# A change to a kernel

A Trainium2 kernel in raw Bass. Each change is traced through the code before it is run; then its result is given, and at the end why.

## The inputs

From the reference program:

~~~python
D_MODEL = 1024
BATCH = 1
SEQ = 256
DEPTH = 1
HEAD_DIM = 64
DIFF_WIDTH = D_MODEL // 2
DIFF_V_DIM = 2 * HEAD_DIM
N_DIFF_HEADS = DIFF_WIDTH // DIFF_V_DIM
MOBA_WIDTH = D_MODEL - DIFF_WIDTH
N_MOBA_HEADS = MOBA_WIDTH // HEAD_DIM
MIX_WIDTH = DIFF_WIDTH + MOBA_WIDTH
DQ_COLS = N_DIFF_HEADS * 2 * HEAD_DIM
DK_COLS = N_DIFF_HEADS * 2 * HEAD_DIM
DV_COLS = N_DIFF_HEADS * DIFF_V_DIM
MQ_COLS = N_MOBA_HEADS * HEAD_DIM
MK_COLS = N_MOBA_HEADS * HEAD_DIM
MV_COLS = N_MOBA_HEADS * HEAD_DIM
IN_WIDTH = DQ_COLS + DK_COLS + DV_COLS + MQ_COLS + MK_COLS + MV_COLS
Q_BLOCK = 128
MOBA_Q_BLOCK = 64
MOBA_BLOCK = 256
MOBA_TOPK = 3
N_BUCKETS = 32
MAX_DISTANCE = 128
N_BIAS_HEADS = N_DIFF_HEADS + N_MOBA_HEADS
N_GROUPS = 4
EXPERTS_PER_GROUP = 8
N_EXPERTS = N_GROUPS * EXPERTS_PER_GROUP
EXPERT_TOPK = 2
EXPERT_FF = D_MODEL // 2
EPS = 1e-6
NEG = -1e30
kernel_name = "hymba_diff_moba_hmoe_block"
_drawn_inputs = setup_inputs
def setup_inputs(seed: int = 0) -> dict:
    key = jax.random.key(seed)
    ks = jax.random.split(key, 24)
    f32 = jnp.float32
    nrm = lambda k, shape, s: jax.random.normal(k, shape, f32) * s
    gain = lambda k, shape: 1.0 + 0.05 * jax.random.normal(k, shape, f32)
    d = D_MODEL
    return {
        "x": nrm(ks[0], (BATCH, SEQ, d), 1.0),
        "c": nrm(ks[1], (BATCH, d), 1.0),
        "w_ada": nrm(ks[2], (DEPTH, d, 6 * d), 0.5 * d ** -0.5),
        "b_ada": nrm(ks[3], (DEPTH, 6 * d), 0.01),
        "pre_mix_gain": gain(ks[4], (DEPTH, d)),
        "post_mix_gain": gain(ks[5], (DEPTH, d)),
        "pre_ffn_gain": gain(ks[6], (DEPTH, d)),
        "post_ffn_gain": gain(ks[7], (DEPTH, d)),
        "w_in": nrm(ks[8], (DEPTH, d, IN_WIDTH), d ** -0.5),
        "lambda_q1": nrm(ks[9], (DEPTH, HEAD_DIM), 0.1),
        "lambda_k1": nrm(ks[10], (DEPTH, HEAD_DIM), 0.1),
        "lambda_q2": nrm(ks[11], (DEPTH, HEAD_DIM), 0.1),
        "lambda_k2": nrm(ks[12], (DEPTH, HEAD_DIM), 0.1),
        "diff_head_gain": gain(ks[13], (DEPTH, DIFF_V_DIM)),
        "w_out": nrm(ks[14], (DEPTH, MIX_WIDTH, d), MIX_WIDTH ** -0.5),
        "rel_bias": nrm(ks[15], (N_BUCKETS, N_BIAS_HEADS), 0.5),
        "w_group": nrm(ks[16], (DEPTH, d, N_GROUPS), d ** -0.5),
        "b_group": nrm(ks[17], (DEPTH, N_GROUPS), 0.01),
        "w_expert": nrm(ks[18], (DEPTH, d, N_EXPERTS), d ** -0.5),
        "b_expert": nrm(ks[19], (DEPTH, N_EXPERTS), 0.01),
        "w_gate": nrm(ks[20], (DEPTH, N_EXPERTS, d, EXPERT_FF), d ** -0.5),
        "w_up": nrm(ks[21], (DEPTH, N_EXPERTS, d, EXPERT_FF), d ** -0.5),
        "w_down": nrm(ks[22], (DEPTH, N_EXPERTS, EXPERT_FF, d), EXPERT_FF ** -0.5),
    }
def setup_inputs(seed=0):
    import zlib
    import numpy as np
    out = dict(_drawn_inputs(seed))
    spreads = {}
    factors = {'post_ffn_gain': 4.15,
     'lambda_q1': 8.0,
     'lambda_k1': 2.767,
     'b_group': 3.262,
     'b_expert': 2.959}
    for name, (base, spread) in spreads.items():
        noise = np.random.default_rng([zlib.crc32(name.encode()), seed]).standard_normal(out[name].shape)
        drawn = base * np.exp(spread * noise) if base else spread * noise
        out[name] = jnp.asarray(drawn.astype(out[name].dtype))
    for name, factor in factors.items():
        out[name] = (out[name] * factor).astype(out[name].dtype)
    return out
~~~

## The kernel

This version passes the check below. Parts that the changes do not touch are left out, as marked.

~~~python
import math
from contextlib import ExitStack
import concourse.bass as bass
from concourse import mybir
P = 128
SEQ, D = 256, 1024
TT = SEQ // P
DC = D // P
HEAD = 64
N_DIFF, N_MOBA = 4, 8
N_BIAS = N_DIFF + N_MOBA
PAIRS = N_DIFF + N_MOBA // 2
N_BUCKETS, MAX_DISTANCE = 32, 128
N_GROUPS, PER_GROUP = 4, 8
N_EXPERTS = N_GROUPS * PER_GROUP
FF = D // 2
# ... lines 17 to 24 left out
SLOTS = 64
# ... lines 26 to 32 left out
        units += ada2[:n]
        ada2 = ada2[n:]
    return units + [("wout", u, 0) for u in range(4)]
# ... lines 36 to 42 stand in the diff
    return n // RING + 1
def buckets():
    exact = N_BUCKETS // 2
# ... lines 46 to 57 left out
def build(nc, x, c, w_ada, b_ada, pre_mix_gain, post_mix_gain, pre_ffn_gain, post_ffn_gain, w_in,
# ... lines 59 to 63 left out
    with ctx:
        def sb(name, shape, dt=f32, at=ctx):
            return at.enter_context(nc.sbuf_tensor(name, shape, dt))
        def sem(name):
            return ctx.enter_context(nc.semaphore(name))
        W, WL = [], []
# ... lines 70 to 75 left out
        G2 = sb("G2", [P, D])
        ident = sb("ident", [P, P])
        ones = sb("ones", [P, P])
        ident16 = sb("ident16", [P, P], bf16)
        stack2 = sb("stack2", [P, SLOTS])
        before = sb("before", [P, P])
        slot_no = sb("slot_no", [P, 2 * SLOTS])
        num32 = sb("num32", [P, TT, N_EXPERTS])
        cT = sb("cT", [P, DC])
        cS = sb("cS", [P, DC])
# ... lines 86 to 90 left out
        LE = N_EXPERTS + 1
        PG = sb("PG", [P, LE, 2, TT])
# ... lines 93 to 96 left out
        rt = sb("rt", [P, 10, TT, N_EXPERTS])
# ... lines 98 to 100 left out
        MOD = sb("MOD", [P, 5 * D], at=early)
        MODG = sb("MODG", [P, D], at=early)
        gain = sb("gain", [P, 3, D], at=early)
        qkT = sb("qkT", [P, 16, SEQ], at=early)
        toe = sb("toe", [P, N_BIAS, SEQ], at=early)
        S = sb("S", [P, 2, 2, 3 * P], at=early)
        PT = sb("PT", [P, 2, 3 * P], at=early)
# ... lines 108 to 113 stand in the diff
        diag = MOD[:, D:2 * D].rearrange("p (n q) -> p n q", n=N_DIFF * TT)
        WH = sb("WH", [P, SPLITS, UW], f32r)
        H3 = sb("H3", [P, 3, TT, D], bf16)
        XT = sb("XT", [P, DC, 2, SLOTS], f32r)
        GU = sb("GU", [P, 2 * FF])
        SG = sb("SG", [P, FC * SLOTS])
# ... lines 120 to 124 left out
        OG = sb("OG", [P, 2, TT, 2 * SLOTS])
        ST = sb("ST", [P, 2, SEQ], f32r)
        gcol = sb("gcol", [P, 2])
        junk = W[0][:, 0:D]
        PS = ctx.enter_context(nc.psum_tensor("PS", [P, 8, 512], f32))
        OUT = PS[:, 0:4, :].rearrange("p (t n) f -> p t (n f)", t=TT)
# ... lines 131 to 137 stand in the diff
        mod_zero, rest_zero, consts, table_set, pool_step = (sem(n) for n in ("mod_zero", "rest_zero", "consts", "table_set", "pool_step"))
        c_silu, toe_mm, toe_ready, mod_mm, mod_row = (sem(n) for n in ("c_silu", "toe_mm", "toe_ready", "mod_mm", "mod_row"))
        stat_sq, stat_std, stat_inv = sem("stat_sq"), sem("stat_std"), sem("stat_inv")
        h_ready, hT_mm, hT_ready = sem("h_ready"), sem("hT_mm"), sem("hT_ready")
        proj_ready, lam_sum, lam_exp, lam_ready = (sem(n) for n in ("proj_ready", "lam_sum", "lam_exp", "lam_ready"))
        score_mm, score_read, negmax, exp_ready, prob_ready = (sem(n) for n in ("score_mm", "score_read", "negmax", "exp_ready", "prob_ready"))
        pt_mm, pt_ready, pv_mm, y_ready = (sem(n) for n in ("pt_mm", "pt_ready", "pv_mm", "y_ready"))
        sq_mm, rms_ready, inv_rms, diag_ready, rms_mm, ydiff_ready = (
            sem(n) for n in ("sq_mm", "rms_ready", "inv_rms", "diag_ready", "rms_mm", "ydiff_ready"))
        out_mm, x2_ready, logit_mm, dve_step = (sem(n) for n in ("out_mm", "x2_ready", "logit_mm", "dve_step"))
        group_sub, group_exp, pair_sub, pair_exp = (sem(n) for n in ("group_sub", "group_exp", "pair_sub", "pair_exp"))
        routed, pos_mm, placed = (sem(n) for n in ("routed", "pos_mm", "placed"))
        hi_ready, lo_ready, split_used = sem("hi_ready"), sem("lo_ready"), sem("split_used")
        onehot_ready, prep_mm, gather_mm, scatT_ready, xt_ready = (
            sem(n) for n in ("onehot_ready", "prep_mm", "gather_mm", "scatT_ready", "xt_ready"))
        gu_read, gt_mm, silu_ready, hid_step, hid_ready = (
            sem(n) for n in ("gu_read", "gt_mm", "silu_ready", "hid_step", "hid_ready"))
        zero_ready, xh_ready, part_ready, rest_ready, h3_ready = (
# ... lines 156 to 161 stand in the diff
        def value_bank(g):
            return 6 + g % 2 if g < N_DIFF else 6
        def output_chunk(g):
            return g if g < N_DIFF else 4 + g
        def by_pairs(eng, pair):
            pair(0)
            with eng.Fori(1, N_EXPERTS // 2) as i:
                pair(i)
        def all_passes(eng, one_pass):
# ... lines 171 to 177 stand in the diff
        def units_before(i, odd, p, u):
            return i * (2 * UPE) + (UPE * odd + u + N_EXPERTS * UPE * p)
        def turn_in_pass(i, odd):
            return odd if isinstance(i, int) else 2
        def ring_slot(odd, u):
            return slot_of(BASE + UPE * odd + u)
# ... lines 184 to 191 left out
        def _(sp):
            def load(n, source):
                k = source.shape[1]
# ... lines 195 to 201 stand in the diff
                else:
                    sp.wait_ge(out_mm, TT)
            for n, (kind, a, b) in enumerate(UNITS):
                if n >= RING:
                    wait_reader(n - RING)
                elif n >= AHEAD:
                    sp.wait_ge(unit_in[n - AHEAD], 16)
# ... lines 209 to 214 left out
            def stream(p):
                first = 32 * p * UPE
                for u in range(2 * UPE):
                    if p == 0:
                        wait_reader(BASE + u - RING)
                    else:
                        sp.wait_ge(split_used, first + u + 1 - RING)
                    load(BASE + first + u, unit_source(u // UPE, u % UPE))
                with sp.Fori(1, N_EXPERTS // 2) as i:
                    for u in range(2 * UPE):
                        sp.wait_ge(split_used, i * (2 * UPE) + (first + u + 1 - RING))
                        load(BASE + u, unit_source(i * 2 + u // UPE, u % UPE))
            stream(0)
# ... lines 228 to 234 stand in the diff
                sp.wait_ge(final_row, t + 1)
                sp.dma_start(out_v[:, t, :], Hn[:, t, :]).then_inc(stored, 16)
            sp.wait_ge(stored, 16 * TT)
        @block.gpsimd
        def _(pool):
            nc.gpsimd.memset(ones[:], 1.0).then_inc(pool_step, 1)
            nc.gpsimd.memset(epsb[:], EPS).then_inc(consts, 1)
            pool.wait_ge(pool_step, 1)
            nc.gpsimd.affine_select(out=ident[:], in_=ones[:], compare_op=ALU.is_equal, fill=0.0, base=0,
                                    pattern=[[-1, P]], channel_multiplier=1).then_inc(consts, 1)
            nc.gpsimd.affine_select(out=flip[:], in_=ones[:], compare_op=ALU.is_equal, fill=0.0, base=1 - P,
                                    pattern=[[1, P]], channel_multiplier=1).then_inc(consts, 1)
            nc.gpsimd.affine_select(out=before[:], in_=ones[:], compare_op=ALU.is_gt, fill=0.0, base=0,
                                    pattern=[[1, P]], channel_multiplier=-1).then_inc(consts, 1)
            nc.gpsimd.iota(slot_no[:], pattern=[[0, 2], [1, SLOTS]], base=0, channel_multiplier=0,
                           allow_small_or_imprecise_dtypes=True).then_inc(consts, 1)
            nc.gpsimd.iota(num32[:], pattern=[[0, TT], [1, N_EXPERTS]], base=-64, channel_multiplier=0,
                           allow_small_or_imprecise_dtypes=True).then_inc(consts, 1)
            nc.gpsimd.memset(MOD[:, 2 * D:5 * D], 0.0).then_inc(rest_zero, 1)
            nc.gpsimd.memset(MODG[:], 0.0).then_inc(rest_zero, 1)
            nc.gpsimd.memset(line[:], NEG).then_inc(pool_step, 1)
            pool.wait_ge(pool_step, 2)
            pool.wait_ge(tab_in, 16)
            spread = buckets()
            for lo, hi, b in spread:
                nc.gpsimd.tensor_scalar(line[:, 255 - hi:256 - lo], ones[0:N_BIAS, 0:1].to_broadcast([N_BIAS, hi - lo + 1]),
                                        tabT[:, b:b + 1], None, ALU.mult).then_inc(table_set, 1)
# ... lines 262 to 269 stand in the diff
            n = N_DIFF * TT
# ... lines 271 to 276 stand in the diff
                pool.wait_ge(cur_ready, m)
                if not isinstance(n, int) or n:
                    pool.wait_ge(onehot_ready, n * (2 * TT))
# ... lines 280 to 303 left out
        def _(act):
            def broadcast(row, n):
                return bass.AP(row.tensor, row.offset, [[0, P], [1, n]])
            with nc.allow_non_contiguous_dma(reason="small columns"):
# ... lines 308 to 316 left out
                act.dma_start(MOD[0:1, 2 * D:5 * D], b_ada[:, 2 * D:5 * D]).then_inc(ada_b_rest, 16)
                act.dma_start(MODG[0:1, :], b_ada[:, 5 * D:6 * D]).then_inc(ada_b_rest, 16)
            def root_mean(n, source, squares):
                nc.scalar.activation(squares, source, ACT.Square, accum_out=st[:, n:n + 1]).then_inc(stat_sq, 1)
                act.wait_ge(stat_sq, n + 1)
                nc.scalar.activation(st[:, n:n + 1], st[:, n:n + 1], ACT.Sqrt, bias=epsb[:], scale=1.0 / D).then_inc(stat_std, 1)
            act.wait_ge(x_in, 16)
# ... lines 324 to 330 stand in the diff
                nc.scalar.copy(hT[:, 4 * (g % 2):4 * (g % 2) + 4, (g // 2) * P:(g // 2 + 1) * P],
                               PS[:, 4 + g, :].rearrange("p (k t) -> p k t", k=4)).then_inc(hT_ready, 1)
            def projection(half):
                b, h = half // 2, half % 2
                act.wait_ge(win_used, half + 1)
                bank = PS[:, projection_bank(b, h), :]
                if b in (2, 5):
                    nc.scalar.copy(Hn[:, h, (b // 3) * 512:(b // 3) * 512 + 512], bank).then_inc(proj_ready, 1)
# ... lines 339 to 345 left out
            def exps(g):
                act.wait_ge(negmax, 2 * (g + 1))
                for m in range(2):
                    for t, cols in ((0, slice(0, P)), (1, slice(P, 3 * P))):
                        col = 16 + 8 * (g % 2) + 2 * t + m
                        nc.scalar.activation(S[:, g % 2, m, cols], S[:, g % 2, m, cols], ACT.Exp,
                                             bias=st[:, col:col + 1],
# ... lines 353 to 399 left out
            for g in range(N_DIFF, PAIRS):
                transposed(g)
                if g + 1 < PAIRS:
                    exps(g + 1)
                if g == 4:
# ... lines 405 to 413 stand in the diff
                root_mean(2 + t, OUT[:, t, :], Hn[:, t, :])
            for t in range(TT):
# ... lines 416 to 486 left out
        def _(dve):
            steps = [0]
            def link(ins):
                steps[0] += 1
                ins.then_inc(dve_step, 1)
                dve.wait_ge(dve_step, steps[0])
            def ada(n):
                _, a, k = ADA_ORDER[n]
                at = UNIT_AT[ADA_ORDER[n]]
                dve.wait_ge(unit_in[slot_of(at)], 16 * uses_of(at))
                if n:
                    dve.wait_ge(ada_used, n)
                if a < 2:
                    m = MOD[:, a * UW:(a + 1) * UW]
                    nc.vector.scalar_tensor_tensor(m, W[slot_of(at)][:, :], cS[:, k:k + 1], m,
                                                   ALU.mult, ALU.add).then_inc(ada_used, 1)
                else:
                    link(nc.vector.scalar_tensor_tensor(MOD[:, 4 * D:5 * D], W[slot_of(at)][:, 0:D], cS[:, k:k + 1],
                                                        MOD[:, 4 * D:5 * D], ALU.mult, ALU.add))
                    nc.vector.scalar_tensor_tensor(MODG[:], W[slot_of(at)][:, D:2 * D], cS[:, k:k + 1],
# ... lines 507 to 514 stand in the diff
                nc.vector.reciprocal(st[:, 48 + n:49 + n], st[:, n:n + 1]).then_inc(stat_inv, 1)
            def modulate(t, scale, shift, n):
                dve.wait_ge(stat_inv, n + 1)
                link(nc.vector.scalar_tensor_tensor(Hn[:, t, :], X[:, t, :], st[:, 48 + n:49 + n], scale, ALU.mult, ALU.mult))
                nc.vector.tensor_tensor(Hn[:, t, :], Hn[:, t, :], shift, ALU.add).then_inc(h_ready, 1)
# ... lines 520 to 533 stand in the diff
            nc.vector.tensor_reduce(st[:, 8:10], lams[:, 0:2, :], AX.X, ALU.add).then_inc(lam_sum, 1)
            dve.wait_ge(lam_exp, 1)
            link(nc.vector.tensor_tensor(st[:, 12:13], st[:, 11:12], st[:, 10:11], ALU.subtract))
            link(nc.vector.tensor_scalar(st[:, 13:14], st[:, 12:13], -LAMBDA_INIT, None, ALU.add))
# ... lines 538 to 540 left out
            def scores(g):
# ... lines 542 to 545 left out
                for t, cols, j in ((0, slice(0, P), slice(P, 2 * P)), (1, slice(P, 3 * P), slice(0, 2 * P))):
                    if g < N_DIFF:
                        bias = toe[:, g:g + 1, j].to_broadcast([P, 2, j.stop - j.start])
                    else:
                        h = N_DIFF + 2 * (g - N_DIFF)
                        bias = toe[:, h:h + 2, j]
# ... lines 552 to 556 left out
            def probabilities(g):
                dve.wait_ge(exp_ready, 4 * (g + 1))
                s0 = 16 + 8 * (g % 2)
                inv = 32 + 4 * (g % 2)
                link(nc.vector.reciprocal(st[:, inv:inv + 4], st[:, s0 + 4:s0 + 8]))
                if g < N_DIFF:
                    for t in range(2):
                        link(nc.vector.tensor_tensor(st[:, 40 + t:41 + t], st[:, inv + 2 * t + 1:inv + 2 * t + 2], st[:, 13:14], ALU.mult))
                for t, cols in ((0, slice(0, P)), (1, slice(P, 3 * P))):
                    for m in range(2):
                        e = S[:, g % 2, m, cols]
                        r = st[:, inv + 2 * t + m:inv + 2 * t + m + 1]
                        if g < N_DIFF and m == 1:
                            r = st[:, 40 + t:41 + t]
                        ins = nc.vector.tensor_scalar(e, e, r, None, ALU.mult)
                        if g >= N_DIFF:
                            ins.then_inc(prob_ready, 1)
                        elif m == 1:
                            link(ins)
                    if g < N_DIFF:
# ... lines 577 to 620 stand in the diff
            for t in range(TT):
                dve.wait_ge(hT_mm, 4 + 2 * (t + 1))
                dve.wait_ge(part_ready, t + 1)
                nc.vector.tensor_tensor(Hn[:, t, :], Hn[:, t, :], H3[:, 0, t, :], ALU.subtract).then_inc(rest_ready, 1)
# ... lines 625 to 631 stand in the diff
            g4 = lambda k: rt[:, k, :, 0:N_GROUPS]
            def spread(v, n):
                return v.rearrange("p (t o) -> p t o", o=1).to_broadcast([P, TT, n])
            def first_of(vals, most, k, n):
                a, b = rt[:, k, :, 0:n], rt[:, k + 1, :, 0:n]
# ... lines 637 to 643 left out
            gm, gw, m1, m2, d, t1 = (st[:, a:a + 2] for a in (32, 34, 36, 38, 44, 40))
# ... lines 645 to 648 left out
            link(nc.vector.tensor_tensor(R[4].rearrange("p t (g j) -> p t g j", g=N_GROUPS),
                                         E.rearrange("p t (g j) -> p t g j", g=N_GROUPS),
                                         g4(3).rearrange("p t (g o) -> p t g o", o=1).to_broadcast([P, TT, N_GROUPS, PER_GROUP]),
                                         ALU.add))
            link(nc.vector.tensor_reduce(m1, R[4], AX.X, ALU.max))
            o1 = first_of(R[4], m1, 5, N_EXPERTS)
            link(nc.vector.scalar_tensor_tensor(R[7], o1, 3.0 * NEG, R[4], ALU.mult, ALU.add))
            link(nc.vector.tensor_reduce(m2, R[7], AX.X, ALU.max))
# ... lines 657 to 662 stand in the diff
            link(nc.vector.tensor_scalar(t1, d, 1.0, None, ALU.add))
            link(nc.vector.reciprocal(t1, t1))
            link(nc.vector.tensor_tensor(t1, t1, gw, ALU.mult))
            link(nc.vector.tensor_tensor(d, d, t1, ALU.mult))
            link(nc.vector.tensor_tensor(R[6], o1, spread(t1, N_EXPERTS), ALU.mult))
            link(nc.vector.tensor_tensor(R[9], o2, spread(d, N_EXPERTS), ALU.mult))
# ... lines 669 to 685 stand in the diff
                    nc.vector.tensor_tensor(WL[ring_slot(odd, u)][:], W[ring_slot(odd, u)][:],
                                            WH[:, (UPE * odd + u) % SPLITS, :].bitcast(f32), ALU.subtract).then_inc(lo_ready, 1)
                def output_low(buf, done):
                    dve.wait_ge(yh_ready, done)
                    nc.vector.scalar_tensor_tensor(YL[:], PS[:, 2:4, :].rearrange("p b f -> p (b f)"), gcol[:, buf:buf + 1],
                                                   YH[:].bitcast(f32), ALU.mult, ALU.subtract).then_inc(yl_ready, 1)
# ... lines 692 to 727 left out
        def _(pe):
            def arrived(unit):
                at = UNIT_AT[unit]
                pe.wait_ge(unit_in[slot_of(at)], 16 * uses_of(at))
            pe.wait_ge(consts, 6)
            def sum_rows(parts, first_bank):
                for b, part in enumerate(parts):
                    last = nc.tensor.matmul(PS[:, first_bank + b, :], ones[:], part, start=True, stop=True)
# ... lines 736 to 743 stand in the diff
                    for half in range(2):
                        for k in range(4):
                            last = nc.tensor.transpose(PS[:, bank + 2 * t + half, k * P:(k + 1) * P],
                                                       Hn[:, t, (4 * half + k) * P:(4 * half + k + 1) * P], ident[:])
                        last.then_inc(hT_mm, 1)
            transpose_h(0, 4)
            pe.wait_ge(hT_ready, 4)
            def projection(b, half):
# ... lines 752 to 757 left out
                if b in (2, 5):
                    for k in range(DC):
                        last = nc.tensor.matmul(PS[:, bank, :], hT[:, k, half * P:(half + 1) * P], w[k],
                                                start=(k == 0), stop=(k == DC - 1))
                else:
                    for s in range(2):
                        c0 = (2 * half + s) * P
                        for k in range(DC):
                            last = nc.tensor.matmul(PS[:, bank, s * SEQ:(s + 1) * SEQ], w[k][:, c0:c0 + P], hT[:, k, :],
# ... lines 767 to 775 left out
            def score(g):
# ... lines 777 to 783 left out
                for t in range(TT):
                    for m in range(2):
                        half = slice(64 * m, 64 * m + 64)
                        last = nc.tensor.matmul(PS[:, 2 + m, (0 if t == 0 else P):(P if t == 0 else 3 * P)],
# ... lines 788 to 790 left out
            def transpose_probabilities(g):
# ... lines 792 to 794 left out
                for m in range(1 if g < N_DIFF else 2):
                    for n in range(3):
                        last = nc.tensor.transpose(PS[:, 4 + m, n * P:(n + 1) * P], S[:, g % 2, m, n * P:(n + 1) * P], ident[:])
                last.then_inc(pt_mm, 1)
            def weigh_values(g):
# ... lines 800 to 813 left out
                        jobs.append((m, slice(64 * m, 64 * m + 64), Hn[:, 0, c0:c0 + HEAD], Hn[:, 1, c0:c0 + HEAD]))
                for m, rows, v0, v1 in jobs:
                    nc.tensor.matmul(PS[rows, bank, 0:SEQ], v0, PT[:, m, 0:SEQ], start=True, stop=False)
# ... lines 817 to 823 stand in the diff
                    pe.wait_ge(mod_row, a - 1)
                sum_rows([MODG[:, 0:512], MODG[:, 512:1024]] if a == 5 else mod_parts(a), 0)
# ... lines 826 to 856 left out
            for n in range(N_DIFF * TT):
                last = nc.tensor.matmul(PS[:, 7, n:n + 1], sq[:, n * P:(n + 1) * P], ones[:, 0:1], start=True, stop=True)
# ... lines 859 to 873 left out
            def project_out(t, rows, begin, end):
                for k in rows:
                    arrived(("wout", k // 2, 0))
                    for half in range(2):
                        wo = W[slot_of(UNIT_AT["wout", k // 2, 0])][:, (k % 2) * D + half * 512:(k % 2) * D + half * 512 + 512]
                        last = nc.tensor.matmul(PS[:, 2 * t + half, :], qkT[:, output_chunk(k), t * P:(t + 1) * P], wo,
# ... lines 880 to 893 left out
            pe.wait_ge(zero_ready, 1)
# ... lines 895 to 897 left out
            for t in range(TT):
                lg = PS[:, 0, t * 36:(t + 1) * 36]
                for k in range(DC):
                    nc.tensor.matmul(lg, hT[:, k, t * P:(t + 1) * P], wr[:, k, :], start=(k == 0), stop=False)
# ... lines 902 to 908 stand in the diff
            nc.tensor.matmul(PS[:, 1, E:2 * E], before[:], m1, start=False, stop=True)
            nc.tensor.matmul(PS[:, 1, 2 * E:3 * E], ones[:], m0, start=True, stop=False)
            nc.tensor.matmul(PS[:, 1, 2 * E:3 * E], ones[:], m1, start=False, stop=True).then_inc(pos_mm, 1)
            pe.wait_ge(placed, 1)
            pe.wait_ge(h3_ready, TT)
            def one_pass(p):
                def gather(n, buf, turn):
# ... lines 916 to 918 left out
                    for k in range(DC):
                        for t in range(TT):
                            for part in range(3):
                                last = nc.tensor.matmul(PS[:, 2, k * SLOTS:(k + 1) * SLOTS], H3[:, part, t, k * P:(k + 1) * P],
# ... lines 923 to 925 left out
                def transpose_gate_up(n):
                    pe.wait_ge(gu_read, n + 1)
                    for q in range(2 * FC):
                        last = nc.tensor.matmul(PS[:, 0, q * SLOTS:(q + 1) * SLOTS], GU[:, q * P:(q + 1) * P], stack2[:],
                                                start=True, stop=True)
                    last.then_inc(gt_mm, 1)
                def prepare(buf):
                    for t in range(TT):
                        nc.tensor.transpose(PS[:, 1, :].bitcast(bf16)[:, t * P:(t + 1) * P], OH[:, buf, t, :], ident16[:])
                    for t in range(TT):
                        last = nc.tensor.matmul(PS[:, 1, SEQ:SEQ + 1], OG[:, buf, t, :], ones[:, 0:1],
                                                start=(t == 0), stop=(t == TT - 1))
                    last.then_inc(prep_mm, 1)
                def scatter(n, buf):
                    pe.wait_ge(yl_ready, n + 1)
                    for t in range(TT):
                        for half in range(2):
                            for y in (YH, YL):
                                last = nc.tensor.matmul(PS[:, 4 + 2 * t + half, :], ST[:, buf, t * P:(t + 1) * P],
# ... lines 945 to 947 left out
                def unit(n, at, outs):
                    for high in (True, False):
                        pe.wait_ge(hi_ready if high else lo_ready, n + 1)
                        w = WH[:, at % SPLITS, :] if high else WL[ring_slot(0, at)][:]
                        for q in range(4):
                            bank, lhsT, begin, end = outs(q, high)
                            last = nc.tensor.matmul(PS[:, bank, :], lhsT, w[:, q * 512:(q + 1) * 512],
                                                    start=begin, stop=end)
                    last.then_inc(split_used, 1)
                def gate_up(n, odd):
                    pe.wait_ge(xt_ready, n + 1)
                    pe.wait_ge(scatT_ready, n * 2 + 2)
                    for u in range(4):
                        def into(q, high):
# ... lines 962 to 1013 left out
~~~

## The check

Each version is built for the chip and then run in the instruction-level simulator with its race detector on. The run must end, and the outputs must be finite and agree with the reference within bounds. A version can fail by a data race, a semaphore race, a deadlock, NaN or inf, wrong values, a read of memory that it has not written, or a refusal by the build. The simulator fills memory that was never written with NaN and refuses most reads of bytes that still belong to an earlier tile.

## Change 1, to the kernel above

~~~diff
--- before.py
+++ after.py
@@ -36,7 +36,10 @@
 UNITS = prologue_units()
 BASE = len(UNITS)
 UNIT_AT = {u: n for n, u in enumerate(UNITS)}
-ADA_ORDER = [u for u in UNITS if u[0] == "ada"]
+def on_tensor(unit):
+    return unit[0] == "ada" and unit[1] == 0 and unit[2] % 2 == 1
+ADA_ORDER = [u for u in UNITS if u[0] == "ada" and not on_tensor(u)]
+FIRST_ADA = DC // 2
 def slot_of(n):
     return n % RING
 def uses_of(n):
@@ -108,6 +111,7 @@
         tabT = sb("tabT", [N_BIAS, N_BUCKETS], at=early)
         line = sb("line", [N_BIAS, 3 * P], at=early)
         flip = sb("flip", [P, P], at=early)
+        cSb = PT[:].rearrange("p m n -> p (m n)")[:, 256:768].rearrange("p (k m) -> p k m", m=P)
         lams = PT[:, 0, 0:4 * HEAD].rearrange("p (n d) -> p n d", n=4)
         early.close()
         sq = MOD[:, 0:D]
@@ -131,7 +135,7 @@
         ACC = PS[:, 4:8, :].rearrange("p (t n) f -> p t (n f)", t=TT)
         line_dram = nc.dram_tensor("line_dram", [N_BIAS, 3 * P], f32).ap()
         unit_in = [sem(f"unit_in{s}") for s in range(RING)]
-        ada_used, win_used = sem("ada_used"), sem("win_used")
+        ada_used, ada_mm, win_used, cs_ready = sem("ada_used"), sem("ada_mm"), sem("win_used"), sem("cs_ready")
         c_in, x_in, ada_b_in, ada_b_rest, pre_gain_in, gain_in, tab_in, lam_in = (
             sem(n) for n in ("c_in", "x_in", "ada_b_in", "ada_b_rest", "pre_gain_in", "gain_in", "tab_in", "lam_in"))
         router_in, hgain_in, line_out, toe_in = (sem(n) for n in ("router_in", "hgain_in", "line_out", "toe_in"))
@@ -156,6 +160,7 @@
             sem(n) for n in ("zero_ready", "xh_ready", "part_ready", "rest_ready", "h3_ready"))
         yh_ready, yl_ready, scat_mm = sem("yh_ready"), sem("yl_ready"), sem("scat_mm")
         cur_ready, pass_shift, final_row, stored = sem("cur_ready"), sem("pass_shift"), sem("final_row"), sem("stored")
+        gained = sem("gained")
         block = ctx.enter_context(nc.Block())
         def projection_bank(b, half):
             return 2 * (b % 2) + half if b < 3 else half
@@ -171,7 +176,7 @@
             one_pass(0)
             most = eng.value_load(maxcnt[0:1, 0:1], min_val=0, max_val=SEQ)
             for p in range(1, PASSES):
-                with eng.If(most > SLOTS * p):
+                with eng.If(most > 16 * p):
                     one_pass(p)
         def experts_before(i, odd, p):
             return i * 2 + (odd + N_EXPERTS * p)
@@ -195,7 +200,9 @@
                 sp.dma_start(W[slot_of(n)][:].rearrange("p (k f) -> p k f", k=k), source).then_inc(unit_in[slot_of(n)], 16)
             def wait_reader(n):
                 kind, a, b = UNITS[n]
-                if kind == "ada":
+                if on_tensor(UNITS[n]):
+                    sp.wait_ge(ada_mm, b // 2 + 1)
+                elif kind == "ada":
                     sp.wait_ge(ada_used, ADA_ORDER.index(UNITS[n]) + 1)
                 elif kind == "win":
                     sp.wait_ge(win_used, 2 * (a + 1))
@@ -228,7 +235,7 @@
             sp.wait_ge(placed, 1)
             most = sp.value_load(maxcnt[0:1, 0:1], min_val=0, max_val=SEQ)
             for p in range(1, PASSES):
-                with sp.If(most > SLOTS * p):
+                with sp.If(most > 16 * p):
                     stream(p)
             out_v = out[0].rearrange("(t p) d -> p t d", p=P)
             for t in range(TT):
@@ -262,8 +269,12 @@
             pool.wait_ge(table_set, len(spread))
             pool.dma_start(line_dram, line[:]).then_inc(line_out, 16)
             pool.wait_ge(line_out, 16)
+            pool.wait_ge(unit_in[DC - 1], 16)
             pool.dma_start(toe[:], bass.AP(line_dram.tensor, 0, [[1, P], [3 * P, N_BIAS], [1, SEQ]])).then_inc(toe_in, 16)
-            pool.wait_ge(consts, 2)
+            pool.wait_ge(consts, 6)
+            nc.gpsimd.memset(slot_no[:, 16:64], 1000.0).then_inc(pool_step, 1)
+            nc.gpsimd.memset(slot_no[:, 80:128], 1000.0).then_inc(pool_step, 1)
+            pool.wait_ge(pool_step, 4)
             nc.gpsimd.tensor_copy(ident16[:], ident[:]).then_inc(consts, 1)
             nc.gpsimd.tensor_tensor(stack2[:], ident[:, 0:SLOTS], ident[:, SLOTS:P], ALU.add).then_inc(consts, 1)
             pool.wait_ge(inv_rms, 1)
@@ -271,6 +282,13 @@
             nc.gpsimd.tensor_tensor(diag, ident[:].rearrange("p (o q) -> p o q", o=1).to_broadcast([P, n, P]),
                                     st[:, 56:56 + n].rearrange("p (n o) -> p n o", o=1).to_broadcast([P, n, P]),
                                     ALU.mult).then_inc(diag_ready, 1)
+            pool.wait_ge(gain_in, 48)
+            pool.wait_ge(mod_row, 2)
+            nc.gpsimd.tensor_tensor(MOD[:, 2 * D:3 * D], MOD[:, 2 * D:3 * D], gain[:, 1, :], ALU.mult).then_inc(gained, 1)
+            pool.wait_ge(mod_row, 4)
+            nc.gpsimd.tensor_tensor(MOD[:, 4 * D:5 * D], MOD[:, 4 * D:5 * D], gain[:, 2, :], ALU.mult).then_inc(gained, 1)
+            pool.wait_ge(mod_row, 5)
+            nc.gpsimd.tensor_tensor(G2[:], G2[:], MODG[:], ALU.mult).then_inc(gained, 1)
             def column(e, buf):
                 nc.gpsimd.tensor_copy(cur[:, buf, :, :], PG[:, bass.ds(e, 1), :, :].rearrange("p e a t -> p (e a) t")).then_inc(cur_ready, 1)
             def prepare(e, buf, m, n):
@@ -324,7 +342,7 @@
             act.wait_ge(consts, 1)
             for t in range(TT):
                 root_mean(t, X[:, t, :], Hn[:, t, :])
-            act.wait_ge(mod_mm, 1)
+            act.wait_ge(ada_mm, DC // 2)
             nc.scalar.copy(MOD[:, 0:D], PS[:, 0:2, :].rearrange("p b f -> p (b f)")).then_inc(mod_row, 1)
             for g in range(4):
                 act.wait_ge(hT_mm, g + 1)
@@ -405,9 +423,14 @@
                     act.wait_ge(sq_mm, 1)
                     nc.scalar.activation(st[:, 56:64], PS[:, 7, 0:N_DIFF * TT], ACT.Sqrt, bias=epsb[:],
                                          scale=1.0 / (2 * HEAD)).then_inc(rms_ready, 1)
-                if g == 5:
-                    act.wait_ge(mod_mm, 3)
-                    nc.scalar.copy(MOD[:, 3 * D:4 * D], PS[:, 0:2, :].rearrange("p b f -> p (b f)")).then_inc(mod_row, 1)
+                part = g - 2
+                act.wait_ge(mod_mm, part - 1)
+                into = MODG[:] if part == 5 else MOD[:, part * D:(part + 1) * D]
+                if part == 4:
+                    nc.scalar.activation(into, PS[:, 0:2, :].rearrange("p b f -> p (b f)"), ACT.Identity,
+                                         bias=ones[:, 0:1]).then_inc(mod_row, 1)
+                else:
+                    nc.scalar.copy(into, PS[:, 0:2, :].rearrange("p b f -> p (b f)")).then_inc(mod_row, 1)
                 outputs(g)
             for t in range(TT):
                 act.wait_ge(out_mm, t + 1)
@@ -507,8 +530,9 @@
                                                    MODG[:], ALU.mult, ALU.add).then_inc(ada_used, 1)
             nc.vector.memset(MOD[:, 0:2 * D], 0.0).then_inc(mod_zero, 1)
             dve.wait_ge(c_silu, 1)
+            nc.vector.tensor_copy(cSb, cS[:].rearrange("p (k two) -> p k two", two=2)[:, :, 1:2].to_broadcast([P, DC // 2, P])).then_inc(cs_ready, 1)
             dve.wait_ge(ada_b_in, 16)
-            for n in range(DC):
+            for n in range(FIRST_ADA):
                 ada(n)
             def inverse(n):
                 dve.wait_ge(stat_std, n + 1)
@@ -520,14 +544,14 @@
             inverse(0)
             inverse(1)
             dve.wait_ge(pre_gain_in, 16)
-            dve.wait_ge(mod_mm, 1)
+            dve.wait_ge(ada_mm, DC // 2)
             link(nc.vector.scalar_tensor_tensor(MOD[:, D:2 * D], PS[:, 2:4, :].rearrange("p b f -> p (b f)"), 1.0, gain[:, 0, :],
                                                 ALU.add, ALU.mult))
             dve.wait_ge(mod_row, 1)
             for t in range(TT):
                 modulate(t, MOD[:, D:2 * D], MOD[:, 0:D], t)
             dve.wait_ge(ada_b_rest, 32)
-            for n in range(DC, 17):
+            for n in range(FIRST_ADA, FIRST_ADA + 9):
                 ada(n)
             dve.wait_ge(lam_in, 64)
             link(nc.vector.tensor_tensor(lams[:, 0:2, :], lams[:, 0:2, :], lams[:, 2:4, :], ALU.mult))
@@ -577,44 +601,37 @@
                         nc.vector.tensor_tensor(S[:, g % 2, 0, cols], S[:, g % 2, 0, cols], S[:, g % 2, 1, cols],
                                                 ALU.add).then_inc(prob_ready, 2)
             scores(0)
-            ada(17)
+            ada(FIRST_ADA + 9)
             probabilities(0)
             for g in range(1, 5):
                 if g == 1:
-                    ada(18)
+                    ada(FIRST_ADA + 10)
                 scores(g)
-                ada(18 + g)
+                ada(FIRST_ADA + 10 + g)
                 probabilities(g)
             scores(5)
+            ada(FIRST_ADA + 15)
+            probabilities(5)
             dve.wait_ge(rms_ready, 1)
             nc.vector.reciprocal(st[:, 56:64], st[:, 56:64]).then_inc(inv_rms, 1)
-            dve.wait_ge(gain_in, 48)
-            dve.wait_ge(mod_mm, 2)
-            nc.vector.tensor_tensor(MOD[:, 2 * D:3 * D], PS[:, 0:2, :].rearrange("p b f -> p (b f)"), gain[:, 1, :],
-                                    ALU.mult).then_inc(mod_row, 1)
-            probabilities(5)
-            ada(23)
             def scale_diff(half):
                 dve.wait_ge(rms_mm, half + 1)
                 yd = qkT[:, 2 * half:2 * half + 2, :].rearrange("p h t -> p (h t)")
                 nc.vector.scalar_tensor_tensor(yd, yd, hgain[:], PS[:, 7, :], ALU.mult, ALU.mult).then_inc(ydiff_ready, 1)
             scores(6)
+            probabilities(6)
             scale_diff(0)
-            probabilities(6)
             scores(7)
-            dve.wait_ge(mod_mm, 4)
-            nc.vector.scalar_tensor_tensor(MOD[:, 4 * D:5 * D], PS[:, 0:2, :].rearrange("p b f -> p (b f)"), 1.0, gain[:, 2, :],
-                                           ALU.add, ALU.mult).then_inc(mod_row, 1)
+            probabilities(7)
             scale_diff(1)
-            probabilities(7)
-            dve.wait_ge(mod_mm, 5)
-            nc.vector.tensor_tensor(G2[:], PS[:, 0:2, :].rearrange("p b f -> p (b f)"), G2[:], ALU.mult).then_inc(mod_row, 1)
+            dve.wait_ge(gained, 3)
             for t in range(TT):
                 inverse(2 + t)
                 dve.wait_ge(stat_inv, 3 + t)
                 link(nc.vector.scalar_tensor_tensor(Hn[:, t, :], OUT[:, t, :], st[:, 50 + t:51 + t], MOD[:, 2 * D:3 * D],
                                                     ALU.mult, ALU.mult))
                 nc.vector.tensor_tensor(X[:, t, :], X[:, t, :], Hn[:, t, :], ALU.add).then_inc(x2_ready, 1)
+            nc.vector.memset(GU[:, 0:256], 0.0).then_inc(zero_ready, 1)
             for t in range(TT):
                 inverse(4 + t)
                 modulate(t, MOD[:, 4 * D:5 * D], MOD[:, 3 * D:4 * D], 4 + t)
@@ -625,7 +642,6 @@
             for t in range(TT):
                 dve.wait_ge(part_ready, TT + t + 1)
                 nc.vector.tensor_tensor(H3[:, 2, t, :], Hn[:, t, :], H3[:, 1, t, :], ALU.subtract).then_inc(h3_ready, 1)
-            nc.vector.memset(GU[:, 0:256], 0.0).then_inc(zero_ready, 1)
             R = [rt[:, k, :, :] for k in range(10)]
             L = logits[:]
             G, E = L[:, :, 0:N_GROUPS], L[:, :, N_GROUPS:]
@@ -657,6 +673,7 @@
             nc.vector.tensor_tensor(d, m2, m1, ALU.subtract).then_inc(pair_sub, 1)
             o2 = first_of(R[7], m2, 8, N_EXPERTS)
             dve.wait_ge(group_exp, 1)
+            nc.vector.tensor_tensor(R[2], o1, o2, ALU.add).then_inc(routed, 1)
             link(nc.vector.tensor_reduce(gw, g4(0), AX.X, ALU.add))
             link(nc.vector.reciprocal(gw, gw))
             dve.wait_ge(pair_exp, 1)
@@ -669,17 +686,16 @@
             link(nc.vector.memset(PG[:], -1.0))
             link(nc.vector.memset(PG[:, :, 1, :], 0.0))
             link(nc.vector.tensor_tensor(gates[:, :, 0:N_EXPERTS], R[6], R[9], ALU.add))
-            nc.vector.tensor_tensor(R[0], o1, o2, ALU.add).then_inc(routed, 1)
             dve.wait_ge(routed, 1)
             dve.wait_ge(pos_mm, 1)
             place = PS[:, 1, 0:TT * N_EXPERTS].rearrange("p (t n) -> p t n", t=TT)
-            link(nc.vector.scalar_tensor_tensor(R[1], place, 1.0, R[0], ALU.add, ALU.mult))
+            link(nc.vector.scalar_tensor_tensor(R[1], place, 1.0, R[2], ALU.add, ALU.mult))
             link(nc.vector.tensor_scalar(posm[:, :, 0:N_EXPERTS], R[1], -1.0, None, ALU.add))
             nc.vector.tensor_reduce(maxcnt[:], PS[0:1, 1, 64:64 + N_EXPERTS], AX.X, ALU.max).then_inc(placed, 1)
             def one_pass(p):
                 if p:
                     dve.wait_ge(onehot_ready, 2 * TT * N_EXPERTS * p)
-                    nc.vector.tensor_scalar(PG[:, :, 0, :], PG[:, :, 0, :], -float(SLOTS), None, ALU.add).then_inc(pass_shift, 1)
+                    nc.vector.tensor_scalar(PG[:, :, 0, :], PG[:, :, 0, :], -16.0, None, ALU.add).then_inc(pass_shift, 1)
                 def split_low(i, odd, u):
                     n = units_before(i, odd, p, u)
                     dve.wait_ge(hi_ready, n + 1)
@@ -736,8 +752,17 @@
                 last.then_inc(mod_mm, 1)
             def mod_parts(a):
                 return [MOD[:, a * D + 512 * b:a * D + 512 * b + 512] for b in range(2)]
-            pe.wait_ge(ada_used, DC)
-            sum_rows(mod_parts(0) + mod_parts(1), 0)
+            pe.wait_ge(cs_ready, 1)
+            for i in range(DC // 2):
+                if i == DC // 2 - 1:
+                    pe.wait_ge(ada_used, FIRST_ADA)
+                    for b, part in enumerate(mod_parts(0) + mod_parts(1)):
+                        nc.tensor.matmul(PS[:, b, :], ones[:], part, start=False, stop=False)
+                arrived(("ada", 0, 2 * i + 1))
+                for b in range(4):
+                    last = nc.tensor.matmul(PS[:, b, :], cSb[:, i, :], W[slot_of(UNIT_AT["ada", 0, 2 * i + 1])][:, b * 512:(b + 1) * 512],
+                                            start=(i == 0), stop=(i == DC // 2 - 1))
+                last.then_inc(ada_mm, 1)
             def transpose_h(first_h, bank):
                 for t in range(TT):
                     pe.wait_ge(h_ready, first_h + t + 1)
@@ -817,7 +842,7 @@
                     last = nc.tensor.matmul(PS[rows, bank, P:SEQ], v1, PT[:, m, SEQ:3 * P], start=False, stop=True)
                 last.then_inc(pv_mm, 1)
             def sum_part(a):
-                pe.wait_ge(ada_used, DC * (a // 2 + 1))
+                pe.wait_ge(ada_used, FIRST_ADA + DC * (a // 2))
                 if a == 2:
                     pe.wait_ge(proj_ready, 12)
                 else:
@@ -902,7 +927,7 @@
                 last = nc.tensor.matmul(lg, ones[0:1, :], brow[0:1, :], start=False, stop=True)
             last.then_inc(logit_mm, 1)
             pe.wait_ge(routed, 1)
-            m0, m1 = rt[:, 0, 0, :], rt[:, 0, 1, :]
+            m0, m1 = rt[:, 2, 0, :], rt[:, 2, 1, :]
             E = N_EXPERTS
             nc.tensor.matmul(PS[:, 1, 0:E], before[:], m0, start=True, stop=True)
             nc.tensor.matmul(PS[:, 1, E:2 * E], ones[:], m0, start=True, stop=False)
~~~

### Trace

1. Hunks in order.
- `on_tensor` marks ada units with a = 0 and odd k. `ADA_ORDER` drops them; `FIRST_ADA` = 4.
- `cSb` is a view of `PT`, flat columns 256:768, shaped [128, 4, 128].
- New semaphores `ada_mm`, `cs_ready`, `gained`.
- All engines and SP: `If(most > 16 * p)` replaces `SLOTS * p`.
- SP `wait_reader`: tensor units wait on `ada_mm`.
- Pool: a wait on `unit_in[7]` before the toe DMA, two memsets of 1000 into `slot_no`, and three gain multiplies on `MOD` and `G2`.
- ACT: waits `ada_mm` 4 and copies parts 2 to 5 out of banks 0 and 1 at g = 4..7.
- DVE: writes `cSb`, runs 20 ada steps instead of 24, moves the reciprocal, `scale_diff` and the `GU` memset, writes `R[2]` with an early `routed`, and shifts `PG` by -16.
- PE: accumulates into banks 0-3 from `cSb`, new `sum_part` threshold, reads `rt[:, 2]`.

2. ada counts. The list has 24 - 4 = 20 entries. DVE runs n = 0..3, then 4..12, then 13 after `scores(0)`, 14 at g = 1, 15..18 for g = 1..4, and 19 after `scores(5)`. Each runs once and in order. `FIRST_ADA + DC * (a // 2)` gives 12 for a = 2, 3 and 20 for a = 4, 5, the ends of the second and third families. SP waits `b // 2 + 1`: k = 1 gives 1, k = 7 gives 4, matching one `ada_mm` per trip.

3. Are the `cSb` bytes free? `PT` has 768 columns; `lams` takes 0:256 and `cSb` 256:768, which are disjoint. The copy takes cS columns 1, 3, 5, 7, broadcast to 128, after `c_silu`. PE waits `cs_ready` before its first read. Later contents of `PT` are probabilities; ACT and DVE have both passed `ada_mm` 4 by then, so the PE reads are complete.

4. The PE accumulation. Trip i = 0 has start=True on all 512 columns of banks 0-3. Trips 1 and 2 add. At i = 3 PE waits `ada_used` 4, adds `ones` times the DVE partial rows (bias included) with start=False, then adds k = 7 with stop. One group per bank, so the Trainium skill's PSUM rule about one `first_mm` clearing another open group is not met. Each trip waits `arrived`, and the final `ada_mm` follows the `ones` reads of `MOD`, so the overwrites of `MOD[:, 0:2D]` by ACT and DVE come after. Sum: even k by DVE, odd k by PE, bias once. Values agree.

5. Does `unit_in[DC - 1]` exist? `wait_reader(BASE + u - RING)` with u up to 11 must name a prologue unit, if UPE = 6 (two units each for gate, up and down), which asks RING of at least 12; the repeated slots in the `Fori` ask that RING divide 12. That gives 12, so index 7 exists. Its first load depends only on earlier loads. No cycle with the toe DMA.

6. `mod_mm` and `mod_row`. The first increment of `mod_mm` is gone, so `sum_part(2..5)` produce 1..4, and ACT waits `part - 1` = 1, 2, 3, 4. `mod_row` becomes 1, then 2..5, all from ACT. `sum_part(3)` waits 2, (4) waits 3, (5) waits 4: banks 0 and 1 are rewritten only after the ACT copy. Part 4 gets +1 through the Identity bias `ones[:, 0:1]`, and Pool multiplies by `gain[:, 2]`, which restores (scale + 1) * gain. Pool touches only SBUF. Pool waits `gain_in` 48, and DVE waits `gained` 3, which also carries part 3 through Pool's wait on `mod_row` 5.

7. Could the reordering deadlock? ACT runs `exps(g + 1)` before each new `mod_mm` wait. `probabilities(5)` therefore does not need the copy at g = 4, and `ada(19)` stands before it. `scale_diff(0)` after `probabilities(6)` needs `exps(6)`, hence `transposed(5)`, hence PE's transposes of 5. A cycle would need PE to await `ydiff_ready` 1 before those transposes. PE lines 826-873 are left out, so the place of these waits cannot be read; no printed line makes a cycle.

8. The earlier `GU` memset. `GU` reuses early memory: for SPLITS of 3 it starts 40960 bytes in, at `gain[:, 2]`; for 2 it starts at `gain[:, 0]`; for 4, at chunk 4 of `qkT`. DVE has passed `stat_std` 4, which ACT raises after `out_mm` 2, so PE's reads of `qkT` are over; `gained` 3 covers `gain`. PE's use of `zero_ready` (lines 895-897) is left out; the target bank of those matmuls and their other waits are not printed. This stays a risk.

9. Routing. `routed` fires after `R[2] = o1 + o2`. Is o2 complete by then? `o1` is read by the next instruction after its `first_of`, so that helper must end in a link, and o2 has the same. `R[0]` still holds the group exponentials, which explains the new slot. `group_exp` is waited first, and no later printed write hits `R[2]`. PE reads `rt[:, 2]`, and DVE multiplies by the same `R[2]`. Bank 1 is read by DVE after `pos_mm`.

10. The 16-wide passes. `slot_no` is built by `iota`; `consts` 6 covers it because six increments precede that wait. The memsets raise `pool_step` to 3 and 4, waited before `ident16`. Columns 16:64 and 80:128 become 1000, so a pass matches only positions 0..15. Position 20 misses pass 0, becomes 4 in pass 1 and matches there. Unrouted entries at -1 become -17 and never match. Rows 16..63 of a slot gather zeros and scatter zeros. The condition `most > 16 * p` is the same on both printed sides, SP and `all_passes`.

11. Are there enough passes? PASSES is left out; if it is SEQ / SLOTS = 4, 64 tokens per expert are covered. 256 tokens with two experts each over 32 experts average 16, and the biases drawn are about 0.03, so a maximum over 64 is unlikely, while one over 16 is near certain. Later passes will really run.

12. Ordering between passes. DVE waits `onehot_ready` at 128p before shifting `PG`; `pass_shift` exists for Pool. `LE` = 33 suggests a prefetch of column 32, which would read `PG[:, 32]` while the shift writes it unless ordered. Pool's pass body is left out. The semaphore counts printed (`units_before`, `first + u + 1 - RING`) carry the pass offset: pass 1 starts at 32 * UPE, and its first wait is 192 + 1 - 12 = 181, consistent with all splits counted.

13. Weighing. Every printed count, alias and operand closes. Open places are the unseen pass body now executed, PE's unseen order in steps 7 and 8, and PASSES. The riskiest new access is `cSb` inside `PT`, closed by `pe.wait_ge(cs_ready, 1)` before and `act.wait_ge(ada_mm, DC // 2)` after. The 16-slot setting exercises the later passes but keeps the arithmetic whole, so it is meant to be right. The forecast is a pass, with a race at a pass boundary as the main alternative.

Verdict before the run: it passes the check (chance of passing: 66 in 100).

### Result

The version passed the check.

## Why change 1 passed

A near version deadlocked:

~~~text
DeadlockException: Deadlock detected!
simulate(): machine quiescent with 36 timeline(s) still parked — deadlock:
  core 0 I-101: parked on SemWait { wait: SyncWait { sync_type: semaphore, id: 113, ant_name: Some("win_used"), wait_mode: sem_ge_imm, wait_value: Some(4), wait_reg: None }, receive_overhead_ns: 0 }
  core 0 I-1929: parked on SemWait { wait: SyncWait { sync_type: semaphore, id: 144, ant_name: Some("lam_exp"), wait_mode: sem_ge_imm, wait_value: Some(1), wait_reg: None }, receive_overhead_ns: 7 }
[cut]
~~~

From that version to this one (the hunks that bear on the fault; 20 others are left out):

~~~diff
--- before.py
+++ after.py
@@ -254,5 +261,5 @@
             nc.gpsimd.memset(MODG[:], 0.0).then_inc(rest_zero, 1)
             nc.gpsimd.memset(line[:], NEG).then_inc(pool_step, 1)
-            pool.wait_ge(pool_step, 4)
+            pool.wait_ge(pool_step, 2)
             pool.wait_ge(tab_in, 16)
             spread = buckets()
@@ -263,8 +270,10 @@
             pool.dma_start(line_dram, line[:]).then_inc(line_out, 16)
             pool.wait_ge(line_out, 16)
+            pool.wait_ge(unit_in[DC - 1], 16)
             pool.dma_start(toe[:], bass.AP(line_dram.tensor, 0, [[1, P], [3 * P, N_BIAS], [1, SEQ]])).then_inc(toe_in, 16)
             pool.wait_ge(consts, 6)
             nc.gpsimd.memset(slot_no[:, 16:64], 1000.0).then_inc(pool_step, 1)
             nc.gpsimd.memset(slot_no[:, 80:128], 1000.0).then_inc(pool_step, 1)
+            pool.wait_ge(pool_step, 4)
             nc.gpsimd.tensor_copy(ident16[:], ident[:]).then_inc(consts, 1)
             nc.gpsimd.tensor_tensor(stack2[:], ident[:, 0:SLOTS], ident[:, SLOTS:P], ALU.add).then_inc(consts, 1)
~~~

The place that could most easily have broken is Pool's counting on `pool_step`. Four memsets raise it: `ones`, `line`, and the two that write 1000.0 into `slot_no`. Before the table loop only the first two stand ahead, so `pool.wait_ge(pool_step, 2)` can be met. The two later memsets follow `pool.wait_ge(consts, 6)`, which six earlier increments satisfy, and `pool.wait_ge(pool_step, 4)` comes after them.

The near version had `pool.wait_ge(pool_step, 4)` before the table loop. Increments 3 and 4 stood further down Pool's own stream, so Pool waited at 2 for ever. The printed code alone decides this: a wait cannot be met by increments that come after it on the same stream and nowhere else.

The printed message does not name Pool; its list is cut. It shows `win_used` at 4, which SP awaits in `wait_reader`, and `lam_exp` at 1, which DVE awaits. With Pool stopped, `line_out` and `toe_in` never fire. Likely ACT and PE stall on the toe chain and leave those two waits unmet, but the linking lines are left out.

The kernel before the change has the same early wait at 2, with no later memset on that semaphore.

On a chip. No chip run of this version is shown, and a pass in the simulator leaves that open.

The trace in hindsight. Step 10 decided the point the near run shows: "The memsets raise `pool_step` to 3 and 4, waited before `ident16`". It did not recount the earlier wait at 2, which only `ones` and `line` feed. Step 6's chain of `mod_mm` 1 to 4, `mod_row` 2 to 5 and `gained` 3 recounts correctly, as do the 20 ada steps of step 2.

The pass settles, for this input, the doubts of steps 7, 8 and 12 about order in left-out lines. Step 9's link inside `first_of`, step 11's PASSES of 4 and step 12's prefetch rested on unprinted lines. Whether PASSES covers more tokens per expert than this input sends is not run.

To carry over. When increments are added to a semaphore that one engine both raises and awaits, recount each wait on it against the increments that stand before it in that engine's stream, and place the raised count after the new instructions.
